# A change to a kernel

A Trainium2 kernel in raw Bass. Each change is traced through the code before it is run; then its result is given, and at the end why.

## The inputs

From the reference program:

~~~python
D_MODEL = 1024
BATCH = 1
SEQ = 256
DEPTH = 1
HEAD_DIM = 64
MOBA_HEADS = 6
RWKV_HEADS = 6
MEM_HEADS = 4
MOBA_W = MOBA_HEADS * HEAD_DIM
RWKV_W = RWKV_HEADS * HEAD_DIM
MEM_W = MEM_HEADS * HEAD_DIM
MIX_W = MOBA_W + RWKV_W + MEM_W
MOBA_BLOCK = 256
MOBA_TOPK = 3
MOBA_QCHUNK = 64
N_BUCKETS = 32
MAX_DISTANCE = 128
DECAY_LORA = 64
AAA_LORA = 64
GATE_LORA = 128
RWKV_COLS = 3 * RWKV_W + DECAY_LORA + AAA_LORA + GATE_LORA
RWKV_GN_EPS = 64e-5
N_MEM = 256
IN_COLS = 3 * MOBA_W + RWKV_COLS + MEM_W
N_EXPERTS = 32
TOP_K = 4
D_EXPERT = D_MODEL
SWIGLU_ALPHA = 1.702
SWIGLU_LIMIT = 7.0
MOE_BLOCK = 128
RMS_EPS = 1e-5
kernel_name = 'hymba_moba_rwkv7_memxattn_moe'
_drawn_inputs = setup_inputs
def setup_inputs(seed: int = 0) -> dict:
    key = jax.random.key(seed)
    ks = jax.random.split(key, 32)
    f32 = jnp.float32
    L = DEPTH
    def nrm(k, shape, s):
        return jax.random.normal(k, shape, f32) * s
    return {
        'x': nrm(ks[0], (BATCH, SEQ, D_MODEL), 1.0),
        'mem': nrm(ks[1], (BATCH, N_MEM, D_MODEL), 1.0),
        'w_in': nrm(ks[2], (L, D_MODEL, IN_COLS), D_MODEL ** -0.5),
        'w_out': nrm(ks[3], (L, MIX_W, D_MODEL), MIX_W ** -0.5),
        'w_mem_kv': nrm(ks[4], (L, D_MODEL, 2 * MEM_W), D_MODEL ** -0.5),
        'g_mix': 1.0 + nrm(ks[5], (L, D_MODEL), 0.02),
        'g_mem': 1.0 + nrm(ks[6], (L, D_MODEL), 0.02),
        'g_ffn': 1.0 + nrm(ks[7], (L, D_MODEL), 0.02),
        'g_final': 1.0 + nrm(ks[8], (D_MODEL,), 0.02),
        'rel_bias': nrm(ks[9], (N_BUCKETS, MOBA_HEADS), 0.3),
        'rwkv_mu': jax.random.uniform(ks[10], (L, RWKV_COLS), f32),
        'rwkv_w0': jax.random.uniform(ks[11], (L, RWKV_W), f32, -6.0, 0.0),
        'rwkv_w_up': nrm(ks[12], (L, DECAY_LORA, RWKV_W), 0.1 * DECAY_LORA ** -0.5),
        'rwkv_a0': nrm(ks[13], (L, RWKV_W), 0.1),
        'rwkv_a_up': nrm(ks[14], (L, AAA_LORA, RWKV_W), 0.5 * AAA_LORA ** -0.5),
        'rwkv_g_up': nrm(ks[15], (L, GATE_LORA, RWKV_W), GATE_LORA ** -0.5),
        'rwkv_k_k': 0.85 + nrm(ks[16], (L, RWKV_W), 0.02),
        'rwkv_k_a': 1.0 + nrm(ks[17], (L, RWKV_W), 0.02),
        'rwkv_r_k': nrm(ks[18], (L, RWKV_HEADS, HEAD_DIM), 0.1),
        'rwkv_gn_g': 1.0 + nrm(ks[19], (L, RWKV_W), 0.02),
        'rwkv_gn_b': nrm(ks[20], (L, RWKV_W), 0.02),
        'w_router': nrm(ks[21], (L, D_MODEL, N_EXPERTS), D_MODEL ** -0.5),
        'b_router': nrm(ks[22], (L, N_EXPERTS), 0.01),
        'w_gate_up': nrm(ks[23], (L, N_EXPERTS, D_MODEL, 2 * D_EXPERT), D_MODEL ** -0.5),
        'b_gate_up': nrm(ks[24], (L, N_EXPERTS, 2 * D_EXPERT), 0.01),
        'w_down': nrm(ks[25], (L, N_EXPERTS, D_EXPERT, D_MODEL), D_EXPERT ** -0.5),
        'b_down': nrm(ks[26], (L, N_EXPERTS, D_MODEL), 0.01),
    }
def setup_inputs(seed=0):
    import zlib
    import numpy as np
    out = dict(_drawn_inputs(seed))
    spreads = {}
    factors = {'g_mem': 3.8,
     'g_final': 8.995,
     'rwkv_w_up': 8.0,
     'rwkv_k_k': 15.755,
     'rwkv_k_a': 3.033,
     'b_gate_up': 8.0,
     'b_down': 8.0,
     'rwkv_gn_g': 3.403,
     'rwkv_gn_b': 3.609,
     'b_router': 3.831}
    for name, (base, spread) in spreads.items():
        noise = np.random.default_rng([zlib.crc32(name.encode()), seed]).standard_normal(out[name].shape)
        drawn = base * np.exp(spread * noise) if base else spread * noise
        out[name] = jnp.asarray(drawn.astype(out[name].dtype))
    for name, factor in factors.items():
        out[name] = (out[name] * factor).astype(out[name].dtype)
    return out
~~~

## The kernel

This version passes the check below. Parts that the changes do not touch are left out, as marked.

~~~python
from contextlib import ExitStack
import concourse.bass as bass
from concourse import mybir
P = 128
T = 256
D = 1024
KT = D // P
TT = T // P
HD = 64
NMOBA, NRWKV, NMEM = 6, 6, 4
NCT = 3
E = 32
TOPK = 4
CAP = 64
CH = 128
NM = NRWKV * T // CH
SLOT = 2048
NSLOT = 12
NG = 11
EPS = 1e-5
GN_EPS = 64e-5
DECAY = 0.6065306597126334
ALPHA, LIMIT = 1.702, 7.0
NEG = -1.0e30
NO_SLOT = 4096.0
# ... lines 26 to 28 left out
ALU = mybir.AluOpType
ACT = mybir.ActivationFunctionType
AX = mybir.AxisListType.X
C_ONE, C_EPS, C_ID, C_MASK, C_LVL, C_BLK, C_BLK64, C_IOTA, C_IOTAE, C_ANTI, C_EHOT, C_STK, C_END = (
    0, 128, 130, 258, 514, 1410, 1538, 1666, 1730, 1762, 1890, 1923, 1955)
P_GMIX, P_GMEM, P_GFFN, P_MU, P_W0, P_A0, P_KK, P_KA, P_RK, P_GNG, P_GNB, P_BR, P_END = (
    0, 8, 16, 24, 35, 38, 41, 44, 47, 50, 53, 56, 57)
UNITS = [0, 1, "mk", "mv"] + list(range(2, NG))
def copies(n):
    return sum(2 if u in (5, 8, 10) else 1 for u in UNITS[:n])
class Chain:
    def __init__(self, eng, sem, base=None):
        self.eng, self.sem, self.base, self.n = eng, sem, base, 0
    def __call__(self, ins):
        self.n += 1
        ins.then_inc(self.sem, 1)
        self.eng.wait_ge(self.sem, self.n if self.base is None else self.base + self.n)
def layer_kernel(nc, xT, x, memT, win, wmem, wout, params, consts, wlora, gup, relb, onehot,
                 wr, bgu, bdown, gffn, gfin, wgu, wdn, out, dbg=None, part=9):
    ctx = ExitStack()
    with ctx:
        def sb(name, cols, dt=F32, rows=P):
            return ctx.enter_context(nc.sbuf_tensor(name, [rows, cols], dt))
        def sem(name):
            return ctx.enter_context(nc.semaphore(name))
        bank = [ctx.enter_context(nc.psum_tensor(f"bank{i}", [P, 512], F32)) for i in range(8)]
        bias_dram = nc.dram_tensor("bias_rows", [NMOBA, 512], F32).ap()
        ring = sb("ring", NSLOT * SLOT)
        spare = sb("spare", 8192)
# ... lines 58 to 63 left out
        relb_s = sb("relb_s", 8, rows=E)
        wr_s = sb("wr_s", KT * E)
        xT_s = sb("xT_s", KT * T)
        qm_s = sb("qm_s", 8 * T)
        vn_s = sb("vn_s", TT * 384)
# ... lines 69 to 72 left out
        mix = sb("mix", 11 * 256)
        stat = sb("stat", 160)
        npass_i = sb("npass_i", 4, I32)
        def slot(k, n=1):
            return ring[:, k * SLOT:(k + n) * SLOT]
        def c_(col, n=128):
            return cst[:, col:col + n]
        def pc(col, n=1):
            return par[:, col:col + n]
        def r3(ap, a):
            return ap.rearrange("p (a n) -> p a n", a=a)
        ident = c_(C_ID)
        ones = c_(C_ONE)
        blk = c_(C_BLK)
        hT = r3(xT_s[:, :], KT)
        wmem_s = r3(spare[:, 0:4096], KT)
        hmT = r3(spare[:, 4096:6144], KT)
        sq = [ring[:, 11 * SLOT:12 * SLOT], spare[:, 6144:8192]]
        rstd = [mix[:, 0:256], mix[:, 256:512]]
        ohot_s = mix[0:E, 512:1024]
        brow_s = mix[0:NMOBA, 1024:1536]
        win_s = [r3(slot(g), KT) for g in range(NG)]
        wout_s = ring[:, 0:4 * SLOT].rearrange("p (k n) -> p k n", k=KT)
        qk = r3(qm_s[:, 0:6 * T], 6)
        mq = r3(qm_s[:, 6 * T:8 * T], 2)
# ... lines 98 to 101 left out
        rw = r3(raw[:, :], 11)
        mx = r3(mix[:, :], 11)
        W3 = 3 * T
        RA = spare[:, 0:1536].rearrange("p (a c r n) -> p a c r n", a=NCT, c=2, r=2)
# ... lines 106 to 121 left out
        AT = ring[:, R0:R0 + 6144].rearrange("p (m n) -> p m n", m=NM)
# ... lines 123 to 151 left out
        MK = r3(raw[:, 128:192], 2)
        MW = r3(raw[:, 192:256], 2)
# ... lines 154 to 171 left out
        def kcol(ap, k):
            return ap[:, (k % 4) * P + (k // 4) * CAP:(k % 4) * P + (k // 4 + 1) * CAP]
        s_mem, s_wmem, s_cst, s_par, s_small = (sem("s_mem"), sem("s_wmem"), sem("s_cst"),
                                                sem("s_par"), sem("s_small"))
        s_ones, s_sqh = sem("s_ones"), sem("s_sqh")
        s_x = [sem("s_x0"), sem("s_x1")]
        s_win = [sem(f"s_win{g}") for g in range(NG)]
        s_ohot, s_browd, s_toep, s_flip, s_flipe = (sem("s_ohot"), sem("s_browd"), sem("s_toep"),
                                                    sem("s_flip"), sem("s_flipe"))
        s_wout, s_xn, s_gffn, s_gfin = sem("s_wout"), sem("s_xn"), sem("s_gffn"), sem("s_gfin")
        s_slot = [sem(f"s_slot{k}") for k in range(NSLOT)]
        s_out = sem("s_out")
        s_sq, s_ss, s_ms, s_rt, s_h = (sem("s_sq"), sem("s_ss"), sem("s_ms"), sem("s_rt"), sem("s_h"))
        s_bps, s_brow, s_lgT, s_lgTe = sem("s_bps"), sem("s_brow"), sem("s_lgT"), sem("s_lgTe")
        s_proj, s_pev = sem("s_proj"), sem("s_pev")
# ... lines 187 to 221 left out
        NPAIR = len(jobs) // 2
        def job(j):
            kind, h = jobs[j]
            b = HD * (h % 2)
            if kind == "moba":
                return (qk[b:b + HD, h // 2, :], qk[b:b + HD, 3 + h // 2, :], b, 128,
                        h // 2, lambda m: vn[:, m, h * HD:(h + 1) * HD])
            return (mq[b:b + HD, h // 2, :], mk[b:b + HD, h // 2, :], b, 256,
                    6 + h // 2, lambda m: mv[:, m, h * HD:(h + 1) * HD])
        block = ctx.enter_context(nc.Block())
        @block.sync
        def _(sp):
            for h in range(2):
                sp.dma_start(hT[:, 4 * h:4 * h + 4, :], xT[:, 4 * h:4 * h + 4, :]).then_inc(s_x[h], 16)
            sp.dma_start(win_s[0], win[0]).then_inc(s_win[0], 16)
            sp.dma_start(hmT, memT).then_inc(s_mem, 16)
            sp.dma_start(win_s[1], win[1]).then_inc(s_win[1], 16)
            sp.dma_start(wmem_s, wmem).then_inc(s_wmem, 16)
            sp.dma_start(cst[:, C_ID:C_END], consts[:, C_ID:C_END]).then_inc(s_cst, 16)
            for g in range(2, NG):
                sp.dma_start(win_s[g], win[g]).then_inc(s_win[g], 16)
            sp.wait_ge(s_brow, 2)
            sp.dma_start(bias_dram, brow_s).then_inc(s_browd, 16)
            sp.wait_ge(s_browd, 16)
            src = bass.AP(tensor=bias_dram.tensor, offset=0,
                          ap=[[1, P], [512, NMOBA], [1, 256]])
            sp.dma_start(toe, src).then_inc(s_toep, 16)
            sp.wait_ge(s_proj, 6)
            sp.dma_start(wout_s, wout.rearrange("(k p) n -> p k n", p=P)).then_inc(s_wout, 16)
            sp.wait_ge(s_Oe, NPAIR)
            sp.dma_start(xn, x.rearrange("(t p) d -> p t d", p=P)).then_inc(s_xn, 16)
            sp.dma_start(gffn_s, gffn.partition_broadcast(P)).then_inc(s_gffn, 16)
            def load(e, k):
                if k < 8:
                    return sp.dma_start(slot(k), wgu[e, k * P:(k + 1) * P, :])
                return sp.dma_start(r3(slot(k), 2),
                                    wdn[e, (k - 8) * 256:(k - 7) * 256, :].rearrange(
                                        "(c p) n -> p c n", p=P))
            sp.wait_ge(s_W, 6 * NCT)
            for k in (4, 5):
                load(0, k).then_inc(s_slot[k], 16)
            sp.wait_ge(s_ops, 2)
            for k in range(6, NSLOT):
                load(0, k).then_inc(s_slot[k], 16)
            sp.wait_ge(s_op, 4)
            for k in range(4):
                load(0, k).then_inc(s_slot[k], 16)
            def wait_free(k, done):
                if k == 7:
                    sp.wait_ge(m_gu, done + 1)
                elif k == 11:
                    sp.wait_ge(m_y, done + 1)
                else:
                    sp.wait_ge(m_used, done * (NSLOT - 2) + (k + 1 if k < 7 else k))
            with sp.Fori(1, E) as e:
                for k in range(NSLOT):
                    wait_free(k, e - 1)
                    load(e, k).then_inc(s_slot[k], 16)
            sp.wait_ge(s_np, 1)
            npass = sp.value_load(npass_i[0:1, 0:1], min_val=1, max_val=T // CAP)
            with sp.If(npass > 1):
                with sp.Fori(1, npass) as c:
                    with sp.Fori(0, E) as e:
                        for k in range(NSLOT):
                            wait_free(k, c * E + e - 1)
                            load(e, k).then_inc(s_slot[k], 16)
            sp.dma_start(gfin_s, gfin.partition_broadcast(P)).then_inc(s_gfin, 16)
            for t in range(TT):
                sp.wait_ge(f_o, t + 1)
                sp.dma_start(out.rearrange("(t p) d -> p t d", p=P)[:, t, :], hn[:, t, :]).then_inc(s_out, 16)
            sp.wait_ge(s_out, 16 * TT)
        @block.gpsimd
        def _(pool):
            pool.memset(rw[:, :, 0:1], 0.0).then_inc(s_pad, 1)
            for l in range(1, 8):
                mask = c_(C_LVL + 128 * (l - 1)).unsqueeze(1).to_broadcast([P, 4, P])
                for g in range(NCT):
                    m4 = slice(4 * g, 4 * g + 4)
                    if l == 1:
                        pool.wait_ge(s_Ae, 4 * g + 4)
                    elif l == 3:
                        pool.wait_ge(s_TE, g + 1)
                    elif l > 3:
                        pool.wait_ge(s_W, NCT * (l - 4) + g + 1)
                    pool.tensor_tensor(Cm[l % 2][:, m4, :], AT[:, m4, 0:P], mask, ALU.mult).then_inc(s_C, 1)
        @block.scalar
        def _(act):
            link = Chain(act, s_act)
            act.dma_start(cst[:, 0:C_ID], consts[:, 0:C_ID]).then_inc(s_ones, 16)
            act.dma_start(par[:, :], params).then_inc(s_par, 16)
            act.dma_start(relb_s[:, 0:NMOBA], relb).then_inc(s_ohot, 16)
            act.dma_start(ohot_s, onehot).then_inc(s_ohot, 16)
            act.dma_start(lora_s[:, :], wlora).then_inc(s_small, 16)
            act.dma_start(gup_s[:, :], gup).then_inc(s_small, 16)
            act.dma_start(wr_s[:, :], wr).then_inc(s_small, 16)
            act.dma_start(bgu_s[:, :], bgu).then_inc(s_small, 16)
            act.dma_start(bdn_s[:, :], bdown).then_inc(s_small, 16)
            act.wait_ge(s_ones, 16)
            for n in range(2):
                if n:
                    act.wait_ge(s_mem, 16)
                    act.activation(r3(sq[1], KT), hmT, ACT.Square).then_inc(s_sq, 1)
                act.wait_ge(s_ss, n + 1)
                act.activation(rstd[n], bank[7 - n][:, 0:256], ACT.Sqrt, scale=1.0 / D,
                               bias=c_(C_EPS, 1)).then_inc(s_rt, 1)
            def projected(u):
                act.wait_ge(s_proj, u + 1)
                ps = bank[u % 3]
                g = UNITS[u]
                if g == "mk":
                    act.activation(mk_s[:, :], ps[:, :], ACT.Copy).then_inc(s_pev, 1)
                elif g == "mv":
                    act.activation(mv_s[:, :], ps[:, :], ACT.Copy).then_inc(s_pev, 1)
                elif g < 5:
                    act.activation(rw[:, 2 * g:2 * g + 2, 1:257], r3(ps[:, :], 2), ACT.Copy).then_inc(s_pev, 1)
                elif g == 5:
                    act.activation(rw[:, 10, 1:257], ps[:, 0:256], ACT.Copy).then_inc(s_pev, 1)
                    act.activation(qk[:, 0, :], ps[:, 256:512], ACT.Copy).then_inc(s_pev, 1)
                elif g < 8:
                    act.activation(qk[:, 2 * g - 11:2 * g - 9, :], r3(ps[:, :], 2), ACT.Copy).then_inc(s_pev, 1)
                elif g == 8:
                    act.activation(qk[:, 5, :], ps[:, 0:256], ACT.Copy).then_inc(s_pev, 1)
                    act.activation(mq[:, 0, :], ps[:, 256:512], ACT.Copy).then_inc(s_pev, 1)
                elif g == 9:
                    act.activation(vn[:, :, 0:256], r3(ps[:, :], 2), ACT.Copy).then_inc(s_pev, 1)
                else:
                    act.activation(mq[:, 1, :], ps[:, 0:256], ACT.Copy).then_inc(s_pev, 1)
                    act.activation(vn[:, :, 256:384], r3(ps[:, 256:512], 2), ACT.Copy).then_inc(s_pev, 1)
            for u in range(5):
                projected(u)
            act.wait_ge(s_mix, 1)
            act.activation(mx[0:64, 0, :], mx[0:64, 0, :], ACT.Tanh).then_inc(s_tanh, 1)
            act.activation(mx[:, 1, :], mx[:, 1, :], ACT.Sigmoid).then_inc(s_tanh, 1)
            for u in range(5, 8):
                projected(u)
# ... lines 357 to 360 left out
            for a in range(NCT):
                act.activation(sw[:, a, :], zw[a], ACT.Sigmoid, bias=pc(P_W0 + a)).then_inc(s_lsig, 1)
            for a in range(NCT):
                act.activation(sig_a[:, a, :], za[a], ACT.Sigmoid, bias=pc(P_A0 + a)).then_inc(s_lsig, 1)
            act.activation(gate[:, 0:2, :], r3(bank[7][:, :], 2), ACT.Copy).then_inc(s_lg, 1)
            act.activation(gate[:, 2, :], bank[4][:, 256:512], ACT.Copy).then_inc(s_lg, 1)
            projected(8)
            act.wait_ge(s_kkn, 1)
# ... lines 369 to 372 left out
            for a in range(NCT):
                for c in range(2):
                    m = 2 * a + c
                    act.activation(epos[:, a, c, :], cum[:, a, c, :], ACT.Exp,
                                   bias=stat[:, m:m + 1], scale=-DECAY).then_inc(s_exp, 1)
                    act.activation(eneg[:, a, c * CH:(c + 1) * CH], cum[:, a, c, 1:129], ACT.Exp,
                                   bias=stat[:, 6 + m:7 + m], scale=DECAY).then_inc(s_exp, 1)
            for u in range(10, 13):
                projected(u)
            def token_major(n, dst):
                act.wait_ge(s_tp, n + 1)
                act.activation(dst, bank[(3, 4, 5, 4)[n]][:, 0:384], ACT.Copy).then_inc(s_tpe, 1)
            for n, dst in enumerate((Vn[:, 0, :], Vn[:, 1, :], Kn, Bn)):
                token_major(n, dst)
            def exponentials(p):
                for i in range(2):
                    j = 2 * p + i
                    w0 = job(j)[3]
                    act.wait_ge(s_Ssb, j + 1)
                    for q, (lo, hi) in enumerate(((0, w0), (w0, w0 + 256))):
                        act.activation(prob[i][:, lo:hi], prob[i][:, lo:hi], ACT.Exp,
                                       bias=stat[:, 32 + 16 * i + q:33 + 16 * i + q],
                                       accum_out=stat[:, 36 + 16 * i + q:37 + 16 * i + q]).then_inc(s_Pe, 1)
            def copy_w(l, g):
                n = NCT * (l - 2) + g
                act.wait_ge(s_W, n + 1)
                act.activation(Wm[:, 4 * g:4 * g + 4, :], r3(bank[n % 2][:, :], 4), ACT.Copy).then_inc(s_We, 1)
            for l in range(2, 8):
                p = l - 2
                copy_w(l, 0)
                copy_w(l, 1)
                if p < NPAIR:
                    exponentials(p)
                    for i in range(2):
                        j = 2 * p + i
                        w = job(j)[3] + 256
                        act.wait_ge(s_PT, j + 1)
                        act.activation(pT[i][:, 0:w], bank[6 + i][:, 0:w], ACT.Copy).then_inc(s_PTe, 1)
                copy_w(l, 2)
                if p < NPAIR:
                    act.wait_ge(s_O, p + 1)
                    act.activation(yT[:, job(2 * p)[4], :], bank[6][:, 0:256], ACT.Copy).then_inc(s_Oe, 1)
            act.wait_ge(s_ops, 2)
            act.activation(osb[:, 0:2, :], r3(bank[7][:, :], 2), ACT.Copy).then_inc(s_osb, 1)
            act.activation(osb[:, 2, :], bank[6][:, 0:256], ACT.Copy).then_inc(s_osb, 1)
            act.wait_ge(s_gc, 1)
            act.activation(tmp, osb, ACT.Square).then_inc(s_gvm, 1)
            act.wait_ge(s_gv, 1)
            act.activation(tmp2[:, 0:2, :], r3(bank[0][:, :], 2), ACT.Sqrt, bias=c_(C_EPS + 1, 1)).then_inc(s_grt, 1)
# ... lines 422 to 428 left out
            act.wait_ge(s_m2, 1)
            act.activation(stat[:, 68:70], stat[:, 68:70], ACT.Sqrt, scale=1.0 / D, bias=c_(C_EPS, 1)).then_inc(s_r2, 1)
            for b in (1, 3):
                act.wait_ge(s_hT2, b + 1)
                act.activation(h2T[:, 2 * b:2 * b + 2, :], r3(bank[4 + b][:, :], 2), ACT.Copy).then_inc(s_hT2e, 1)
            act.wait_ge(s_lgT, 1)
            act.activation(lgT, bank[0][:, 0:256], ACT.Identity, bias=pc(P_BR)).then_inc(s_lgTe, 1)
            for t in range(TT):
                act.wait_ge(s_top, t + 1)
                act.activation(e4[:, 4 * t:4 * t + 4], v8[:, 8 * t:8 * t + 4], ACT.Exp,
                               bias=s4[:, t:t + 1], accum_out=s4[:, 2 + t:3 + t]).then_inc(s_tope, 1)
            def gathered(n):
                act.wait_ge(m_xg, n + 1)
                act.activation(xg_s, bank[6][:, :], ACT.Copy).then_inc(m_xgs, 1)
            def transposed(n):
                act.wait_ge(m_xt, n + 1)
                act.activation(XTs, bank[6][:, :], ACT.Copy).then_inc(m_xts, 1)
            gathered(0)
            transposed(0)
            act.wait_ge(s_np, 1)
            npass = act.value_load(npass_i[0:1, 0:1], min_val=1, max_val=T // CAP)
            with act.Fori(0, npass) as c:
                with act.Fori(0, E) as e:
                    n = c * E + e
                    act.wait_ge(m_g, n + 1)
                    act.activation(sg, g1, ACT.Sigmoid, scale=ALPHA).then_inc(m_sig, 1)
                    gathered(n + 1)
                    act.wait_ge(m_st, n + 1)
                    act.activation(selT, bank[7][:, 0:256], ACT.Copy).then_inc(m_sts, 1)
                    transposed(n + 1)
                    act.wait_ge(m_ht, n + 1)
                    act.activation(hTs, bank[7][:, :], ACT.Copy).then_inc(m_hts, 1)
                    act.wait_ge(m_y, n + 1)
                    act.activation(y_s, bank[2][:, :], ACT.Copy).then_inc(m_ys, 1)
            act.wait_ge(f_sq, 4)
            for t in range(TT):
                act.activation(sqx, x2[:, t, :], ACT.Square, accum_out=stat[:, 80 + t:81 + t]).then_inc(f_ms, 1)
                act.wait_ge(f_ms, t + 1)
            act.wait_ge(f_sq, 5)
            act.activation(stat[:, 82:84], stat[:, 82:84], ACT.Sqrt).then_inc(f_rt, 1)
        @block.vector
        def _(dve):
            link = Chain(dve, s_dve)
            for h in range(2):
                dve.wait_ge(s_x[h], 16)
                hs = slice(4 * h, 4 * h + 4)
                dve.tensor_tensor(r3(sq[0], KT)[:, hs, :], hT[:, hs, :], hT[:, hs, :], ALU.mult).then_inc(s_sqh, 1)
            for n, (h, g) in enumerate(((hT, P_GMIX), (hmT, P_GMEM))):
                dve.wait_ge(s_rt, n + 1)
                dve.wait_ge(s_par, 16)
                link(dve.reciprocal(rstd[n], rstd[n]))
                for k in range(KT):
                    dve.scalar_tensor_tensor(out=h[:, k, :], in0=h[:, k, :], scalar=pc(g + k), in1=rstd[n],
                                             op0=ALU.mult, op1=ALU.mult).then_inc(s_h, 1)
            dve.wait_ge(s_bps, 1)
            dve.tensor_copy(brow_s[:, 0:256], bank[3][0:NMOBA, 0:256]).then_inc(s_brow, 1)
            dve.memset(brow_s[:, 256:512], NEG).then_inc(s_brow, 1)
            dve.wait_ge(s_h, 2 * KT)
            dve.wait_ge(s_pad, 1)
            dve.wait_ge(s_browd, 16)
            def shift(u):
                lo, hi = 2 * u, min(2 * u + 2, 11)
                dve.wait_ge(s_pev, copies(UNITS.index(u)) + 1)
                link(dve.tensor_tensor(mx[:, lo:hi, :], rw[:, lo:hi, 0:256], rw[:, lo:hi, 1:257], ALU.subtract))
                for i in range(lo, hi):
                    ins = dve.scalar_tensor_tensor(out=mx[:, i, :], in0=mx[:, i, :], scalar=pc(P_MU + i),
                                                   in1=rw[:, i, 1:257], op0=ALU.mult, op1=ALU.add)
                    if i < hi - 1:
                        link(ins)
                    else:
                        ins.then_inc(s_mix, 1)
            for u in range(3):
                shift(u)
            dve.wait_ge(s_flip, 1)
            for b in range(3):
                dve.tensor_copy(toep[:, b * 512:(b + 1) * 512], bank[4 + b][:, :]).then_inc(s_flipe, 1)
            dve.wait_ge(s_mix, 3)
            dve.wait_ge(s_proj, UNITS.index("mv") + 1)
            for a in range(NCT):
                link(dve.tensor_scalar(kk_[:, a, :], kv[:, a, :], pc(P_KK + a), None, ALU.mult))
# ... lines 509 to 546 left out
            def scores(p):
                for i in range(2):
# ... lines 549 to 554 left out
                    if j < NMOBA:
                        dve.scalar_tensor_tensor(out=pr[:, 0:128], in0=ps[:, 0:128], scalar=HD ** -0.5,
                                                 in1=toe[:, j, 128:256], op0=ALU.mult,
                                                 op1=ALU.add).then_inc(s_Sb, 1)
                        dve.scalar_tensor_tensor(out=pr[:, 128:384], in0=ps[:, 128:384], scalar=HD ** -0.5,
                                                 in1=toe[:, j, :], op0=ALU.mult, op1=ALU.add).then_inc(s_Sb, 1)
                    else:
                        dve.tensor_scalar(pr[:, 0:256], ps[:, 0:256], HD ** -0.5, None, ALU.mult).then_inc(s_Sb, 1)
                        dve.tensor_scalar(pr[:, 256:512], ps[:, 256:512], HD ** -0.5, None, ALU.mult).then_inc(s_Sb, 1)
                    dve.wait_ge(s_Sb, 2 * j + 1)
                    dve.tensor_reduce(mxc[:, 0:1], pr[:, 0:w0], AX, ALU.max).then_inc(s_Sm, 1)
# ... lines 566 to 569 left out
            def normalise(p):
                for i in range(2):
                    j = 2 * p + i
                    w0 = job(j)[3]
                    w = w0 + 256
                    rc = stat[:, 38 + 16 * i:40 + 16 * i]
                    dve.wait_ge(s_Pe, 2 * j + 2)
                    link(dve.reciprocal(rc, stat[:, 36 + 16 * i:38 + 16 * i]))
                    dve.tensor_scalar(prob[i][:, 0:w0], prob[i][:, 0:w0], rc[:, 0:1], None, ALU.mult).then_inc(s_Pn, 1)
                    dve.tensor_scalar(prob[i][:, w0:w], prob[i][:, w0:w], rc[:, 1:2], None, ALU.mult).then_inc(s_Pn, 1)
# ... lines 580 to 609 left out
            def own(bk, w):
                return r3(bank[bk][:, 0:NCT * w], NCT)
# ... lines 612 to 695 left out
            def pick_expert(e):
                col = cst[0:E, bass.ds(e + C_EHOT, 1)]
                dve.tensor_copy(pick, col.to_broadcast([E, CAP])).then_inc(m_pick, 1)
            def select(e):
                for t in range(TT):
                    ins = dve.tensor_scalar(sel[:, t, :], iota, RKs[:, t, :][:, bass.ds(e, 1)], None, ALU.is_equal)
                    ins.then_inc(m_sel, 1)
# ... lines 703 to 730 left out
            NB = 2
            with dve.Fori(0, npass) as c:
                with dve.Fori(0, E) as e:
# ... lines 734 to 752 left out
                    pick_expert(e + 1)
                    dve.tensor_copy(pick_d, cst[0:E, bass.ds(e + C_EHOT, 1)].to_broadcast([E, CAP])).then_inc(m_pickd, 1)
                    dve.wait_ge(m_g, n + 1)
                    lk(dve.scalar_tensor_tensor(out=tu, in0=u1, scalar=1.0, in1=g1, op0=ALU.add, op1=ALU.mult))
                    dve.wait_ge(m_sig, n + 1)
                    dve.tensor_tensor(h_s, tu, sg, ALU.mult).then_inc(m_h, 1)
                    for q in range(4):
                        t, h = q // 2, q % 2
                        dve.wait_ge(m_sc, n * 4 + (q + 1))
                        dve.tensor_tensor(x2[:, t, h * 512:h * 512 + 512], bank[2 + q][:, :],
                                          x2[:, t, h * 512:h * 512 + 512], ALU.add).then_inc(m_acc, 1)
                    dve.wait_ge(m_acc, n * 4 + 5)
                    assert lk.n == NB, lk.n
                lk = Chain(dve, s_dvl, base=(c + 1) * (E * NB) + c)
                lk(dve.tensor_scalar(RKs, RKs, -float(CAP), None, ALU.add))
            for q in range(4):
                t, h = q // 2, q % 2
                dve.wait_ge(f_sc, q + 1)
                dve.tensor_tensor(x2[:, t, h * 512:h * 512 + 512], bank[2 + q][:, :],
                                  x2[:, t, h * 512:h * 512 + 512], ALU.add).then_inc(f_sq, 1)
            lf = Chain(dve, s_f)
            dve.wait_ge(f_ms, 2)
            dve.tensor_scalar(stat[:, 82:84], stat[:, 80:82], 1.0 / D, EPS, ALU.mult, ALU.add).then_inc(f_sq, 1)
            dve.wait_ge(f_rt, 1)
            lf(dve.reciprocal(stat[:, 82:84], stat[:, 82:84]))
            dve.wait_ge(s_gfin, 16)
            for t in range(TT):
                dve.scalar_tensor_tensor(out=hn[:, t, :], in0=x2[:, t, :], scalar=stat[:, 82 + t:83 + t],
                                         in1=gfin_s, op0=ALU.mult, op1=ALU.mult).then_inc(f_o, 1)
        @block.tensor
        def _(pe):
            mm = pe.matmul
            def norm_sum(n):
                for k in range(KT):
                    if n == 0 and k % 4 == 0:
                        pe.wait_ge(s_sqh, k // 4 + 1)
                    i = mm(bank[7 - n][:, 0:256], ones, r3(sq[n], KT)[:, k, :], start=k == 0, stop=k == KT - 1)
                i.then_inc(s_ss, 1)
            def unit_start(u):
                if u >= 3:
                    pe.wait_ge(s_pev, copies(u - 2))
            def channels(out_ap, w, h, ready=False):
                for k in range(KT):
                    if ready:
                        pe.wait_ge(s_h, k + 1)
                    i = mm(out_ap, w[:, k, :], h[:, k, :], start=k == 0, stop=k == KT - 1)
                return i
            def tokens(ps, col, ncol, w, h, lo):
                for t in range(TT):
                    for k in range(KT):
                        i = mm(ps[:, col + t * ncol:col + (t + 1) * ncol], h[:, k, t * P:(t + 1) * P],
                               w[:, k, lo:lo + ncol], start=k == 0, stop=k == KT - 1)
                return i
            pe.wait_ge(s_ones, 16)
            norm_sum(0)
            pe.wait_ge(s_ohot, 32)
            mm(bank[3][0:NMOBA, 0:512], relb_s[:, 0:NMOBA], ohot_s, start=True, stop=True).then_inc(s_bps, 1)
            three = lambda b: [bank[b][:, 0:256], bank[b][:, 256:512], bank[b + 1][:, 0:256]]
            for u, g in enumerate(UNITS):
                unit_start(u)
                ps = bank[u % 3]
                if g == "mk":
                    pe.wait_ge(s_wmem, 16)
                    pe.wait_ge(s_h, 2 * KT)
                    for a in range(2):
                        i = channels(ps[:, a * 256:(a + 1) * 256], wmem_s[:, :, a * P:(a + 1) * P], hmT)
                    i.then_inc(s_proj, 1)
                    continue
                if g == "mv":
                    tokens(ps, 0, 256, wmem_s, hmT, 256).then_inc(s_proj, 1)
                    continue
                pe.wait_ge(s_win[g], 16)
                if g == 9:
                    i = tokens(ps, 0, 256, win_s[g], hT, 0)
                else:
                    i = channels(ps[:, 0:256], win_s[g][:, :, 0:P], hT, ready=g == 0)
                    if g == 10:
                        i = tokens(ps, 256, 128, win_s[g], hT, 128)
                    else:
                        i = channels(ps[:, 256:512], win_s[g][:, :, P:2 * P], hT)
                i.then_inc(s_proj, 1)
                if g == 0:
                    pe.wait_ge(s_sq, 1)
                    norm_sum(1)
                if g == 2:
                    pe.wait_ge(s_cst, 16)
                    pe.wait_ge(s_toep, 16)
                    for b in range(3):
                        i = mm(bank[4 + b][:, :], c_(C_ANTI), toep[:, b * 512:(b + 1) * 512], start=True, stop=True)
                    i.then_inc(s_flip, 1)
# ... lines 843 to 869 left out
            def token_major(n):
                for a in range(NCT):
                    src = (vv[:, a, 0:128], vv[:, a, 128:256], kt[:, a, 0:128], bt[:, a, 0:128])[n]
                    i = pe.transpose(bank[(3, 4, 5, 4)[n]][:, a * P:(a + 1) * P], src, ident)
                i.then_inc(s_tp, 1)
            def attend_scores(p):
                for part_ in range(2):
                    for i in range(2):
                        q_, k_, _, w0 = job(2 * p + i)[0:4]
                        if part_ == 0:
                            mm(bank[6 + i][:, 0:w0], q_[:, 0:128], k_[:, 0:w0], start=True, stop=True)
                        else:
                            mm(bank[6 + i][:, w0:w0 + 256], q_[:, 128:256], k_, start=True, stop=True).then_inc(s_S, 1)
            def attend_transpose(p):
                for i in range(2):
                    w0 = job(2 * p + i)[3]
                    pr, pb = prob[i], bank[6 + i]
                    pe.wait_ge(s_Pn, 4 * p + 2 * i + 2)
                    pe.transpose(pb[:, 0:128], pr[:, 0:128], ident)
                    if w0 == 256:
                        pe.transpose(pb[:, 256:384], pr[:, 128:256], ident)
                    pe.transpose(pb[:, 128:256], pr[:, w0:w0 + 128], ident)
                    pe.transpose(pb[:, w0 + 128:w0 + 256], pr[:, w0 + 128:w0 + 256], ident).then_inc(s_PT, 1)
# ... lines 893 to 903 left out
                for i in range(2):
                    r = mm(o[i][:, lo:256], heads[i][5](1), pT[i][:, 256:256 + w0], start=False, stop=True)
                r.then_inc(s_O, 1)
            pe.wait_ge(s_kkrt, 2)
            token_major(0)
            token_major(1)
            pe.wait_ge(s_pev, 16)
            pe.wait_ge(s_rwp, 1)
            attend_scores(0)
            token_major(2)
            pe.wait_ge(s_tpe, 2)
            token_major(3)
            for m2 in range(NM // 2):
# ... lines 917 to 936 left out
            def w_step(l, g):
                n = NCT * (l - 2) + g
                pe.wait_ge(s_C, NCT * (l - 1) + g + 1)
                pe.wait_ge(s_TE, n + 1)
                if l == 2:
                    pe.wait_ge(s_TE, NCT)
                if n >= 2:
                    pe.wait_ge(s_We, n - 1)
                for q in range(4):
                    i = mm(bank[n % 2][:, q * P:(q + 1) * P], Cm[l % 2][:, 4 * g + q, :], Tm[:, 4 * g + q, :],
                           start=True, stop=True)
                i.then_inc(s_W, 1)
            def y_step(l, g):
                n = NCT * (l - 2) + g
                y = 2 + 2 * (n % 2)
                pe.wait_ge(s_We, n + 1)
                if n >= 2:
                    pe.wait_ge(s_TE, NCT + n - 1)
                for q in range(4):
                    m = 4 * g + q
                    if l < 7:
                        mm(bank[y][:, q * P:(q + 1) * P], Em[:, m, :], Wm[:, m, :], start=True, stop=True)
                    i = mm(bank[y + 1][:, q * P:(q + 1) * P], Wm[:, m, :], Em[:, m, :], start=True, stop=True)
                i.then_inc(s_Y, 1)
# ... lines 961 to 982 left out
            def solve(c):
                pe.wait_ge(s_sole, 3 * c + 1)
                for a, h in pairs:
                    i = mm(bank[4 + h][:, a * P:(a + 1) * P], Em[:, a * 4 + c * 2 + h, :], G_s[:, a * P:(a + 1) * P],
                           start=True, stop=True)
                i.then_inc(s_sol, 1)
            def out_part(c, a, h, which):
                m, b = a * 4 + c * 2 + h, HD * h
                o = bank[7 - a // 2][b:b + HD, (a % 2) * 256 + c * CH:(a % 2) * 256 + (c + 1) * CH]
                vs = slice(a * P + b, a * P + b + HD)
                if which == 0:
                    return mm(o, U_s[:, vs], AT[:, m, 128:256], start=False, stop=True)
                if which == 1:
                    return mm(o, Vn[:, c, vs], AT[:, m, 384:512], start=True, stop=False)
                return mm(o, X1[b:b + HD, a, :], RA[b:b + HD, a, 1, 1, :], start=False, stop=False)
# ... lines 998 to 1022 left out
            def project_out(n, tiles):
                t, h = n // 2, n % 2
                for k in tiles:
                    i = mm(bank[2 + n][:, :], yT[:, k, t * P:(t + 1) * P], wout_s[:, k, h * 512:(h + 1) * 512],
                           start=k == 0, stop=k == 5)
                return i
# ... lines 1029 to 1072 left out
            def gather(n):
                pe.wait_ge(m_sel, n * 2 + 2)
                for t in range(TT):
                    for h in range(2):
                        i = mm(bank[6][h * CAP:(h + 1) * CAP, :], sel[:, t, :], hn[:, t, h * 512:(h + 1) * 512],
                               start=t == 0, stop=t == 1)
                i.then_inc(m_xg, 1)
            def turn(n):
                pe.wait_ge(m_xgs, n + 1)
                for b in range(4):
                    i = pe.transpose(bank[6][:, b * P:(b + 1) * P], xg_s[:, b * P:(b + 1) * P], ident)
                i.then_inc(m_xt, 1)
            def scatter(done):
                for q in range(4):
                    t, h = q // 2, q % 2
                    hs = slice(h * CAP, (h + 1) * CAP)
                    mm(bank[2 + q][:, :], selT[hs, t * P:(t + 1) * P], y_s[hs, :],
                       start=True, stop=True).then_inc(done, 1)
# ... lines 1091 to 1099 left out
                    def gate_up(lhs, w, first, last):
                        for b in range(2):
                            for h in range(2):
                                i = mm(bank[b][h * CAP:(h + 1) * CAP, :], lhs,
                                       w[:, h * 1024 + b * 512:h * 1024 + (b + 1) * 512], start=first, stop=last)
                        return i
# ... lines 1106 to 1144 left out
def _bucket_onehot():
    import math
    import numpy as np
    n = np.maximum(255 - np.arange(256), 0)
    nf = np.maximum(n, 1).astype(np.float32)
    large = 16 + (np.log(nf / np.float32(16)) / np.float32(math.log(8.0)) * np.float32(16)).astype(np.int32)
    b = np.where(n < 16, n, np.minimum(large, 31))
    oh = np.zeros((32, 512), np.float32)
    oh[b, np.arange(256)] = 1.0
    return oh
# ... lines 1155 to 1174 left out
def kernel(**inputs):
# ... lines 1176 to 1179 left out
    A = {k: np.asarray(v) for k, v in inputs.items()}
# ... lines 1181 to 1204 left out
    args = [nc.dram_tensor(k, v.shape, mb.dt.from_np(v.dtype), kind="ExternalInput").ap()
            for k, v in arrays.items()]
    out = nc.dram_tensor("out", (T, D), mb.dt.float32, kind="ExternalOutput").ap()
# ... lines 1208 to 1211 left out
~~~

## The check

Each version is built for the chip and then run in the instruction-level simulator with its race detector on. The run must end, and the outputs must be finite and agree with the reference within bounds. A version can fail by a data race, a semaphore race, a deadlock, NaN or inf, wrong values, a read of memory that it has not written, or a refusal by the build. The simulator fills memory that was never written with NaN and refuses most reads of bytes that still belong to an earlier tile. The race detector takes semaphore waits and drains, with what follows from them, as order. Queue order serves between TensorE's matmuls and transposes, except in the row-tile case below; on another engine it does not order a compute instruction's write after an earlier compute instruction's read, whatever the distance. It also counts as data races, when nothing orders them, two engines on one PSUM bank and 32-partition quadrant, reads included; two matmuls from different row tiles of one tiling mode into one bank and quadrant; and two Pool instructions in which different Q7 cores both read or both write the same 16 partitions, the cores being counted from each operand's start partition. A wait on an engine's compute instruction covers its earlier compute instructions. Most reads of SBUF or PSUM bytes last written under another tensor's name are refused, padding included.

## Change 1, to the kernel above

~~~diff
--- before.py
+++ after.py
@@ -87,8 +87,10 @@
         hT = r3(xT_s[:, :], KT)
         wmem_s = r3(spare[:, 0:4096], KT)
         hmT = r3(spare[:, 4096:6144], KT)
-        sq = [ring[:, 11 * SLOT:12 * SLOT], spare[:, 6144:8192]]
-        rstd = [mix[:, 0:256], mix[:, 256:512]]
+        xg = r3(slot(11), KT)
+        sq = [r3(qm_s[:, :], KT), r3(spare[:, 6144:8192], KT)]
+        rstd = [vn_s[:, 0:256], vn_s[:, 256:512]]
+        sums = vn_s[:, 512:768]
         ohot_s = mix[0:E, 512:1024]
         brow_s = mix[0:NMOBA, 1024:1536]
         win_s = [r3(slot(g), KT) for g in range(NG)]
@@ -175,6 +177,8 @@
                                                 sem("s_par"), sem("s_small"))
         s_ones, s_sqh = sem("s_ones"), sem("s_sqh")
         s_x = [sem("s_x0"), sem("s_x1")]
+        s_win0 = [sem("s_win0a"), sem("s_win0b")]
+        s_xg, s_sqm = sem("s_xg"), sem("s_sqm")
         s_win = [sem(f"s_win{g}") for g in range(NG)]
         s_ohot, s_browd, s_toep, s_flip, s_flipe = (sem("s_ohot"), sem("s_browd"), sem("s_toep"),
                                                     sem("s_flip"), sem("s_flipe"))
@@ -232,8 +236,9 @@
         @block.sync
         def _(sp):
             for h in range(2):
-                sp.dma_start(hT[:, 4 * h:4 * h + 4, :], xT[:, 4 * h:4 * h + 4, :]).then_inc(s_x[h], 16)
-            sp.dma_start(win_s[0], win[0]).then_inc(s_win[0], 16)
+                hs = slice(4 * h, 4 * h + 4)
+                sp.dma_start(hT[:, hs, :], xT[:, hs, :]).then_inc(s_x[h], 16)
+                sp.dma_start(win_s[0][:, hs, :], win[0][:, hs, :]).then_inc(s_win0[h], 16)
             sp.dma_start(hmT, memT).then_inc(s_mem, 16)
             sp.dma_start(win_s[1], win[1]).then_inc(s_win[1], 16)
             sp.dma_start(wmem_s, wmem).then_inc(s_wmem, 16)
@@ -316,11 +321,16 @@
             act.dma_start(wr_s[:, :], wr).then_inc(s_small, 16)
             act.dma_start(bgu_s[:, :], bgu).then_inc(s_small, 16)
             act.dma_start(bdn_s[:, :], bdown).then_inc(s_small, 16)
+            act.wait_ge(s_par, 16)
+            for k in range(KT):
+                if k % 4 == 0:
+                    act.wait_ge(s_x[k // 4], 16)
+                act.activation(xg[:, k, :], hT[:, k, :], ACT.Copy, scale=pc(P_GMIX + k)).then_inc(s_xg, 1)
             act.wait_ge(s_ones, 16)
             for n in range(2):
                 if n:
                     act.wait_ge(s_mem, 16)
-                    act.activation(r3(sq[1], KT), hmT, ACT.Square).then_inc(s_sq, 1)
+                    act.activation(sq[1], hmT, ACT.Square).then_inc(s_sq, 1)
                 act.wait_ge(s_ss, n + 1)
                 act.activation(rstd[n], bank[7 - n][:, 0:256], ACT.Sqrt, scale=1.0 / D,
                                bias=c_(C_EPS, 1)).then_inc(s_rt, 1)
@@ -347,7 +357,7 @@
                 else:
                     act.activation(mq[:, 1, :], ps[:, 0:256], ACT.Copy).then_inc(s_pev, 1)
                     act.activation(vn[:, :, 256:384], r3(ps[:, 256:512], 2), ACT.Copy).then_inc(s_pev, 1)
-            for u in range(5):
+            for u in range(2, 5):
                 projected(u)
             act.wait_ge(s_mix, 1)
             act.activation(mx[0:64, 0, :], mx[0:64, 0, :], ACT.Tanh).then_inc(s_tanh, 1)
@@ -472,14 +482,26 @@
             for h in range(2):
                 dve.wait_ge(s_x[h], 16)
                 hs = slice(4 * h, 4 * h + 4)
-                dve.tensor_tensor(r3(sq[0], KT)[:, hs, :], hT[:, hs, :], hT[:, hs, :], ALU.mult).then_inc(s_sqh, 1)
-            for n, (h, g) in enumerate(((hT, P_GMIX), (hmT, P_GMEM))):
-                dve.wait_ge(s_rt, n + 1)
-                dve.wait_ge(s_par, 16)
-                link(dve.reciprocal(rstd[n], rstd[n]))
-                for k in range(KT):
-                    dve.scalar_tensor_tensor(out=h[:, k, :], in0=h[:, k, :], scalar=pc(g + k), in1=rstd[n],
-                                             op0=ALU.mult, op1=ALU.mult).then_inc(s_h, 1)
+                link(dve.tensor_tensor(sq[0][:, hs, :], hT[:, hs, :], hT[:, hs, :], ALU.mult))
+            dve.tensor_reduce(sums, sq[0].rearrange("p k t -> p t k"), AX, ALU.add).then_inc(s_sqh, 1)
+            dve.wait_ge(s_rt, 1)
+            link(dve.reciprocal(rstd[0], rstd[0]))
+            dve.wait_ge(s_xg, KT)
+            for k in range(KT):
+                dve.tensor_tensor(hT[:, k, :], xg[:, k, :], rstd[0], ALU.mult).then_inc(s_h, 1)
+            def divided(u):
+                dve.wait_ge(s_proj, u + 1)
+                dve.tensor_tensor(rw[:, 2 * u:2 * u + 2, 1:257], r3(bank[u][:, :], 2),
+                                  rstd[0].unsqueeze(1).to_broadcast([P, 2, T]), ALU.mult).then_inc(s_pev, 1)
+            dve.wait_ge(s_sq, 1)
+            dve.wait_ge(s_ss, 1)
+            dve.tensor_reduce(sums, sq[1].rearrange("p k t -> p t k"), AX, ALU.add).then_inc(s_sqm, 1)
+            divided(0)
+            dve.wait_ge(s_rt, 2)
+            link(dve.reciprocal(rstd[1], rstd[1]))
+            for k in range(KT):
+                dve.scalar_tensor_tensor(out=hmT[:, k, :], in0=hmT[:, k, :], scalar=pc(P_GMEM + k), in1=rstd[1],
+                                         op0=ALU.mult, op1=ALU.mult).then_inc(s_h, 1)
             dve.wait_ge(s_bps, 1)
             dve.tensor_copy(brow_s[:, 0:256], bank[3][0:NMOBA, 0:256]).then_inc(s_brow, 1)
             dve.memset(brow_s[:, 256:512], NEG).then_inc(s_brow, 1)
@@ -497,6 +519,7 @@
                         link(ins)
                     else:
                         ins.then_inc(s_mix, 1)
+            divided(1)
             for u in range(3):
                 shift(u)
             dve.wait_ge(s_flip, 1)
@@ -782,19 +805,17 @@
         @block.tensor
         def _(pe):
             mm = pe.matmul
-            def norm_sum(n):
-                for k in range(KT):
-                    if n == 0 and k % 4 == 0:
-                        pe.wait_ge(s_sqh, k // 4 + 1)
-                    i = mm(bank[7 - n][:, 0:256], ones, r3(sq[n], KT)[:, k, :], start=k == 0, stop=k == KT - 1)
-                i.then_inc(s_ss, 1)
+            def norm_sum(n, ready):
+                pe.wait_ge(ready, 1)
+                mm(bank[7 - n][:, 0:256], ones, sums, start=True, stop=True).then_inc(s_ss, 1)
             def unit_start(u):
                 if u >= 3:
                     pe.wait_ge(s_pev, copies(u - 2))
-            def channels(out_ap, w, h, ready=False):
+            def channels(out_ap, w, h, first=False):
                 for k in range(KT):
-                    if ready:
-                        pe.wait_ge(s_h, k + 1)
+                    if first:
+                        pe.wait_ge(s_xg, k + 1)
+                        pe.wait_ge(s_win0[k // 4], 16)
                     i = mm(out_ap, w[:, k, :], h[:, k, :], start=k == 0, stop=k == KT - 1)
                 return i
             def tokens(ps, col, ncol, w, h, lo):
@@ -803,10 +824,6 @@
                         i = mm(ps[:, col + t * ncol:col + (t + 1) * ncol], h[:, k, t * P:(t + 1) * P],
                                w[:, k, lo:lo + ncol], start=k == 0, stop=k == KT - 1)
                 return i
-            pe.wait_ge(s_ones, 16)
-            norm_sum(0)
-            pe.wait_ge(s_ohot, 32)
-            mm(bank[3][0:NMOBA, 0:512], relb_s[:, 0:NMOBA], ohot_s, start=True, stop=True).then_inc(s_bps, 1)
             three = lambda b: [bank[b][:, 0:256], bank[b][:, 256:512], bank[b + 1][:, 0:256]]
             for u, g in enumerate(UNITS):
                 unit_start(u)
@@ -821,19 +838,25 @@
                 if g == "mv":
                     tokens(ps, 0, 256, wmem_s, hmT, 256).then_inc(s_proj, 1)
                     continue
-                pe.wait_ge(s_win[g], 16)
+                if g:
+                    pe.wait_ge(s_win[g], 16)
                 if g == 9:
                     i = tokens(ps, 0, 256, win_s[g], hT, 0)
                 else:
-                    i = channels(ps[:, 0:256], win_s[g][:, :, 0:P], hT, ready=g == 0)
+                    h_in = xg if g < 2 else hT
+                    channels(ps[:, 0:256], win_s[g][:, :, 0:P], h_in, first=g == 0)
+                    if g == 0:
+                        pe.wait_ge(s_ones, 16)
+                        norm_sum(0, s_sqh)
+                        pe.wait_ge(s_ohot, 32)
+                        mm(bank[3][0:NMOBA, 0:512], relb_s[:, 0:NMOBA], ohot_s, start=True, stop=True).then_inc(s_bps, 1)
+                    if g == 1:
+                        norm_sum(1, s_sqm)
                     if g == 10:
                         i = tokens(ps, 256, 128, win_s[g], hT, 128)
                     else:
-                        i = channels(ps[:, 256:512], win_s[g][:, :, P:2 * P], hT)
+                        i = channels(ps[:, 256:512], win_s[g][:, :, P:2 * P], h_in)
                 i.then_inc(s_proj, 1)
-                if g == 0:
-                    pe.wait_ge(s_sq, 1)
-                    norm_sum(1)
                 if g == 2:
                     pe.wait_ge(s_cst, 16)
                     pe.wait_ge(s_toep, 16)
~~~

### Trace

1. Hunks in order.
 - Buffers: `xg` takes ring slot 11; `sq[0]` moves to `qm_s`, `rstd` and `sums` to `vn_s`.
 - Semaphores: `s_win0[0..1]`, `s_xg` and `s_sqm` are added.
 - Sync: `win[0]` arrives in two halves, interleaved with the x halves.
 - Scalar: eight `ACT.Copy` writes of `xg`, scaled by `P_GMIX`; `projected` starts at unit 2.
 - Vector: squares, a reduce into `sums`, `hT = xg * rstd[0]`, a reduce for mem, `divided(0)`, the hmT scaling, and after `s_browd` `divided(1)`. Both `divided` calls increment `s_pev`.
 - Tensor: each norm is one matmul on `sums`, placed inside units 0 and 1; units 0 and 1 multiply `xg`.

2. Buffers. `qm_s` has 8*256 = 2048 columns, which `sq[0]` fills. `vn_s` has 2*384 = 768, so 0:256, 256:512 and 512:768 fit exactly. Does a later writer hit live data? Scalar first writes `qk` at unit 7. By then it has waited `s_ss` 1, set by the matmul that waited `s_sqh`, which the reduce of `sq[0]` raised. `vn` is first written at unit 11, after Scalar's wait for `s_mix` 1, which Vector raises in `shift(0)`, behind `divided(1)`'s read of `rstd[0]`. `xg` ends at columns 11*2048..12*2048, and `win_s` stops at slot 10. Later ring views whose offsets are omitted cannot be placed.

3. Norm order. Vector: square, `link` twice, reduce, `s_sqh` = 1. Tensor waits `s_sqh` 1 and raises `s_ss` to 1. The second reduce into `sums` waits `s_sq` 1 and `s_ss` 1, so both the matmul's read of old `sums` and the Square output are covered. `norm_sum(1, s_sqm)` then reads the new sums. The values agree: summing eight k slices and then multiplying by ones gives the old sum of eight matmuls. Bank 7 serves n=0, bank 6 n=1.

4. hT and parameters. Vector overwrites hT after `s_xg` 8, by which time Scalar's eight reads are complete; its own square reads were covered by `link`. Tensor reads hT only from g=2, after mk's `s_h` 16. The removed `dve.wait_ge(s_par, 16)` is replaced through Scalar, which waits `s_par` before `xg`, and Vector waits `s_xg`. hmT is covered through `s_sq`, since Scalar waited `s_mem`. The per-partition scale is an operand the Trainium skill allows an ACTIVATE (ScalarE: Activation LUTs); on Copy specifically the builder's handling is not stated.

5. Deadlock. Unit 0 first half needs `s_xg` 1..8 and the two `s_win0`; Scalar issues those before waiting `s_ss`. Then norm 0, the `s_bps` matmul, second half, `s_proj` 1. Vector goes `s_rt` 1, hT, `s_sqm`, `divided(0)` on `s_proj` 1, then `s_rt` 2. Tensor unit 1 needs `s_sqm`, raised before `divided(0)`. `s_browd` needs `s_brow` 2, which Vector raises before waiting. No cycle appears. Arithmetic of `divided`: (w·xg)·rstd equals w·(xg·rstd), as rstd varies by token only; one PSUM input, one SBUF.

6. `s_pev`, which formerly only Scalar incremented. `unit_start` waits `copies(u - 2)`: unit 3 waits 1, unit 4 waits 2, unit 5 waits 3, unit 6 waits 4, unit 7 waits 5. Increments now: Vector `divided(0)` and `divided(1)`; Scalar `projected(2)`, `projected(3)`, ... Can the count 2 at unit 4 come from the wrong one?
 - `divided(0)` precedes the hmT scaling on Vector; mk waits `s_h` 16, so `projected(2)` (on `s_proj` 3) follows `divided(0)`. Count 1 is unambiguous and unit 3 safely takes bank 0.
 - `divided(1)` sits after `dve.wait_ge(s_browd, 16)`, a store to DRAM issued behind the window loads. Mk does not wait for it: `s_h` 16 was raised earlier. `projected(2)` waits only `s_proj` 3. Nothing orders `projected(2)` against `divided(1)`.
 So `s_pev` = 2 can be `divided(0)` + `divided(1)`, or `divided(0)` + `projected(2)`. Unit 4's wait at 2 can be met by either engine's increment.

7. Consequence. Unit 4 is g=2 and writes `bank[4 % 3]` = bank 1, which `divided(1)` reads. Its other wait is `s_win[2]`; `s_toep`, which would imply `s_browd`, comes only after its matmuls. If `projected(2)` supplied the second count, Tensor writes bank 1 with nothing ordering `divided(1)`'s read: a PSUM conflict, and possibly unit 2's values in rows of unit 1.
 Unit 5 waits 3 and needs bank 2 read by `projected(2)`: any three increments include it, as Vector has only two. Unit 6 at 4 likewise includes `projected(3)`. Unit 7 at 5 needs both Vector increments and three Scalar ones, so from there the count is exact. Vector's own `shift(1)` waits 2, which is not ambiguous, as `link` in `shift(0)` already covers `divided(0)` and `divided(1)`; `shift(2)` waits 5 and is exact.

8. Which form comes first? If the store lands quickly, `divided(1)` reads bank 1 in time and the visible fault is the ambiguous wait: unordered increments from Vector and Scalar on one semaphore. If the store is delayed behind the window loads, bank 1 may be overwritten before the read and a data race may be reported first. The ambiguity itself exists on every schedule, as no wait joins the two engines between those increments; the overwritten bank depends on timing.

9. Forecast: failure on `s_pev`, whose threshold of 2 no longer names one set of increments. A semaphore race is the likeliest report, with a bank 1 data race close behind. The remaining accesses visible in the change are ordered.

Verdict before the run: it fails with a semaphore race (chance of passing: 4 in 100).

### Result

The version failed with a data race.

~~~text
PsumBankConflict: PSUM bank conflict (core 0): DVE READ(bank1) and the earlier PE WRITE(bank1) both use PSUM bank 1, partitions 0-31, and nothing orders them: the earlier instruction is PE instruction #83 and engine DVE is only synchronized with PE instructions through #35.
Prior Instruction I-1503 :  PE Matmult out=[dt.float32@bank1_set+256:[[512, 128], [1, 256]]] in=[dt.float32@xT_s_set+1792:[[2048, 128], [1, 256]], dt.float32@ring_set+6016:[[24576, 128], [1, 128]]] start_tensor_calc=False stop_tensor_calc=True tile_size=(128, 128) tile_position=(0, 0)  update:S[s_proj]++1
Current Instruction I-690 : DVE TensorTensor wait:S[s_proj]>=2 out=[dt.float32@raw_set+515:[[2827, 128], [257, 2], [1, 256]]] in=[dt.float32@bank1_set:[[512, 128], [1, 512]], dt.float32@vn_s_set:[[768, 128], [0, 2], [1, 256]]] op=AluOpType.mult  update:S[s_pev]++1
~~~

## Trying a fix

Steps 6 and 7 found this. PE #83 is unit 4's `s_proj` matmul into bank 1; the DVE read is `divided(1)`, synchronized only through PE #35. The repair must put `divided(1)` before `projected(2)`; issuing it ahead of the hmT scaling makes mk's `s_h` wait do so.

~~~diff
--- before.py
+++ after.py
@@ -498,4 +498,5 @@
             dve.tensor_reduce(sums, sq[1].rearrange("p k t -> p t k"), AX, ALU.add).then_inc(s_sqm, 1)
             divided(0)
+            divided(1)
             dve.wait_ge(s_rt, 2)
             link(dve.reciprocal(rstd[1], rstd[1]))
@@ -520,5 +521,4 @@
                     else:
                         ins.then_inc(s_mix, 1)
-            divided(1)
             for u in range(3):
                 shift(u)
~~~

Both Vector increments of `s_pev` now precede the sixteenth `s_h`, hence mk, `s_proj` 3 and `projected(2)`; count 2 then means both reads are done, and unit 4 may take bank 1. Unit 1 needs only `s_sqm`, `xg` and `win[1]`, all independent of the hmT scaling, so no cycle forms. The total of 16 is unchanged. The rows written in `rw` avoid the pad column. The remaining risk is a left-out alias of `vn_s`, `qm_s` or slot 11. Chance of passing: 88 in 100.

The patched version passed the check.

In the run with `divided(1)` moved ahead the check found no race, deadlock or wrong value; the patched version was not run on a chip. It cures the fault and keeps the whole change. It gives up overlap: the hmT scaling and the reciprocal of `rstd[1]` now wait for `s_proj` 2, the end of unit 1. Just after that reciprocal, before the scaling, would also serve. Putting `divided(1)` before `projected(2)` is not the only repair, as the "must" above has it: a semaphore of Vector's own on which units 3 and 4 wait, with the `s_pev` thresholds recounted, would order the reads too.

## Why change 1 failed

A PSUM bank reuse that only a count orders needs its reader, a later compute instruction of the reader's engine, or an instruction ordered after one of these, to be in every set of increments that can meet its threshold; the check states the other half, one bank and quadrant, two engines, no order. Before the change Scalar alone incremented `s_pev`, in unit order, so a count of 2 meant that unit 1 was evacuated.

A chip would be harmed where unit 4 runs first: its sums replace unit 1's before `divided(1)` reads them. Where the two accesses overlap, the Trainium skill (PSUM — Partial Sum Buffer) says that the hardware does not arbitrate.

The trace in hindsight. The cause was reached in steps 6 and 7; step 9 ranked it wrongly. Step 8 rightly left both orders open, with the bank 1 race first when the store is late, but did not trace which of them the printed order favours; step 9 and the verdict then put the semaphore race first. If `projected(2)` supplies the second count and unit 4 writes bank 1 before the read, `divided(1)` must read bank 1 before its own `.then_inc(s_pev, 1)` can complete, so the conflict is met at the read, ahead of that late increment.

The printed order favoured that schedule. `divided(1)` stood after the hmT scaling, `brow_s` and the `bias_dram` store, whereas mk needs only `s_wmem` 16 and `s_h` 16, and unit 4 needs only `s_win[2]` besides the count.

Step 7's "unit 2's values in rows of unit 1" should name unit 4, which is g=2. The same step correctly counts units 5 to 7. Step 5 lets Scalar issue the two `s_win0`; Sync's loads raise them, and its finding of no cycle stands.

The semaphore race named as the first fault, which no printed run reports, is absent from the patched version: both engines still increment `s_pev`, but Vector's two increments come before Scalar's first.

To carry over. When some evacuations move to another engine but keep the shared counting semaphore, list for each reuse of a buffer, a PSUM bank among them, which increments can meet its threshold. If a set omits the buffer's reader and holds nothing ordered after the read, and no other wait orders the read, the reuse races. Where that set meets the count and the overwrite comes before the read, the conflict is met at the read, ahead of the missing increment.
